# A change to a kernel

A Trainium2 kernel in raw Bass for eight cores. Each change is traced through the code before it is run; then its result is given, and at the end why.

## The inputs

From the reference program:

~~~python
D_MODEL = 1024
BATCH = 8
SEQ = 2048
DEPTH = 1
MLA_HEADS = D_MODEL // 128
QK_NOPE_DIM = 64
QK_ROPE_DIM = 32
V_HEAD_DIM = 64
Q_LORA_RANK = 3 * D_MODEL // 8
KV_LORA_RANK = D_MODEL // 4
MLA_WIDTH = MLA_HEADS * V_HEAD_DIM
CONV_CHANNELS = D_MODEL - MLA_WIDTH
CONV_WIDTH = 31
ROPE_THETA = 10000.0
Q_BLOCK = 128
N_EXPERTS = 16
CAPACITY_FACTOR = 2
D_FF_EXPERT = 2 * D_MODEL
IN_COLS = Q_LORA_RANK + KV_LORA_RANK + QK_ROPE_DIM + 2 * CONV_CHANNELS
DEEPNORM_ALPHA = (2.0 * DEPTH) ** 0.25
DEEPNORM_BETA = (8.0 * DEPTH) ** -0.25
LN_EPS = 1e-5
RMS_EPS = 1e-6
def setup_inputs(seed: int = 0) -> dict:
    key = jax.random.key(seed)
    ks = jax.random.split(key, 24)
    f32 = jnp.float32
    L = DEPTH
    def nrm(k, shape, scale):
        return jax.random.normal(k, shape, f32) * scale
    def gain(k, shape):
        return 1.0 + 0.02 * jax.random.normal(k, shape, f32)
    x = jax.random.normal(ks[0], (BATCH, SEQ, D_MODEL), f32)
    offsets = jax.random.randint(ks[1], (BATCH, 1), 0, 64, dtype=jnp.int32)
    positions = jnp.arange(SEQ, dtype=jnp.int32)[None, :] + offsets
    return {
        "x": x,
        "positions": positions,
        "emb_ln_g": gain(ks[2], (D_MODEL,)),
        "emb_ln_b": nrm(ks[3], (D_MODEL,), 0.02),
        "w_in": nrm(ks[4], (L, D_MODEL, IN_COLS), D_MODEL ** -0.5),
        "q_norm_g": gain(ks[5], (L, Q_LORA_RANK)),
        "w_qb": nrm(ks[6], (L, Q_LORA_RANK, MLA_HEADS * (QK_NOPE_DIM + QK_ROPE_DIM)), Q_LORA_RANK ** -0.5),
        "kv_norm_g": gain(ks[7], (L, KV_LORA_RANK)),
        "w_kvb": nrm(ks[8], (L, KV_LORA_RANK, MLA_HEADS * (QK_NOPE_DIM + V_HEAD_DIM)), KV_LORA_RANK ** -0.5),
        "conv_w": nrm(ks[9], (L, CONV_WIDTH, CONV_CHANNELS), CONV_WIDTH ** -0.5),
        "conv_b": nrm(ks[10], (L, CONV_CHANNELS), 0.02),
        "conv_ln_g": gain(ks[11], (L, CONV_CHANNELS)),
        "conv_ln_b": nrm(ks[12], (L, CONV_CHANNELS), 0.02),
        "w_o": nrm(ks[13], (L, MLA_WIDTH + CONV_CHANNELS, D_MODEL), D_MODEL ** -0.5 * DEEPNORM_BETA),
        "ln1_g": gain(ks[14], (L, D_MODEL)),
        "ln1_b": nrm(ks[15], (L, D_MODEL), 0.02),
        "w_router": nrm(ks[16], (L, D_MODEL, N_EXPERTS), D_MODEL ** -0.5),
        "w_gate": nrm(ks[17], (L, N_EXPERTS, D_MODEL, D_FF_EXPERT), D_MODEL ** -0.5),
        "w_up": nrm(ks[18], (L, N_EXPERTS, D_MODEL, D_FF_EXPERT), D_MODEL ** -0.5),
        "w_down": nrm(ks[19], (L, N_EXPERTS, D_FF_EXPERT, D_MODEL), D_FF_EXPERT ** -0.5 * DEEPNORM_BETA),
        "ln2_g": gain(ks[20], (L, D_MODEL)),
        "ln2_b": nrm(ks[21], (L, D_MODEL), 0.02),
    }
~~~

## The kernel

This version passes the check below. Parts that the changes do not touch are left out, as marked.

~~~python
import contextlib
import numpy as np
import ml_dtypes
import concourse.bass as bass
import concourse.mybir as mybir
from concourse.bass_utils import run_bass_kernel_spmd
F32 = mybir.dt.float32
BF16 = mybir.dt.bfloat16
I32 = mybir.dt.int32
AF = mybir.ActivationFunctionType
ALU = mybir.AluOpType
AX = mybir.AxisListType
S = 2048
D = 1024
NT = 16
H = 8
E = 16
CAP = 256
FF = 2048
ALPHA = float(2.0 ** 0.25)
LN_EPS = 1e-5
RMS_EPS = 1e-6
SCALE = float(96.0 ** -0.5)
PI = float(np.pi)
TWO_PI = float(2.0 * np.pi)
NBIS = 28
FG = 512
NCH = FF // FG
FPC = FG // 128
NWB = 5
PRE = [c for c in range(7, E * NCH) if c % 3 == 1]
class Arena:
    LO = 16512
    HI = 229344
    def __init__(self, nc):
        self.nc = nc
        self.free = [(self.LO, self.HI)]
        self.pending = []
        self.n = 0
        self.live = {}
    def alloc(self, name, shape, dtype, top=False):
        esz = 2 if dtype == BF16 else 4
        nbytes = esz
        for d_ in shape[1:]:
            nbytes *= d_
        nbytes = (nbytes + 63) // 64 * 64
        order = list(enumerate(self.free))
        for i, (lo, hi) in order[::-1] if top else order:
            if hi - lo >= nbytes:
                if top:
                    self.free[i] = (lo, hi - nbytes)
                    lo = hi - nbytes
                else:
                    self.free[i] = (lo + nbytes, hi)
                self.n += 1
                t = self.nc.alloc_sbuf_tensor_at("%s_%d" % (name, self.n), list(shape), dtype, offset=lo)
                self.live[id(t)] = (lo, lo + nbytes)
                return t
        raise RuntimeError("SBUF arena out of memory for %s (%d bytes) free=%s" % (name, nbytes, self.free))
# ... lines 60 to 65 stand in the diff
        out = []
        for lo, hi in segs:
            if lo == hi:
                continue
            if out and out[-1][1] == lo:
                out[-1] = (out[-1][0], hi)
            else:
                out.append((lo, hi))
        self.free = out
def build():
    nc = bass.Bass("TRN2", target_bir_lowering=False)
    ar = Arena(nc)
    st = contextlib.ExitStack()
    def sem(name):
        return st.enter_context(nc.semaphore(name))
    def din(name, shape, dtype=F32):
        return nc.dram_tensor(name, list(shape), dtype, kind="ExternalInput").ap()
    x_d = din("x", [S, D])
    pos_d = din("pos", [128, 512], I32)
    g0pk_d = din("emb_ln_g_pk", [128, 8])
    b0pk_d = din("emb_ln_b_pk", [128, 8])
    g0_d = din("emb_ln_g", [128, D])
    b0_d = din("emb_ln_b", [128, D])
    w_in_d = din("w_in", [D, 1696])
    qg_d = din("q_norm_g", [128, 3])
    wqb_d = din("w_qb", [384, 768])
    kvg_d = din("kv_norm_g", [128, 2])
    wkvb_d = din("w_kvb", [256, 1024])
    cw_d = din("conv_w", [128, 4 * 31])
    cb_d = din("conv_b", [128, 4])
    clg_d = din("conv_ln_g", [128, 4])
    clb_d = din("conv_ln_b", [128, 4])
    wo_d = din("w_o", [D, D])
    g1_d = din("ln1_g", [128, D])
    b1_d = din("ln1_b", [128, D])
    wr_d = din("w_router", [D, E])
    g1pk_d = din("ln1_g_pk", [128, 8])
    b1pk_d = din("ln1_b_pk", [128, 8])
    wgu_d = din("w_gu", [E * NCH, 128, 16 * FG])
    wd_d = din("w_down", [E * NCH, 128, FPC * D])
    g2_d = din("ln2_g", [128, D])
    b2_d = din("ln2_b", [128, D])
    c_identf_d = din("c_identf", [128, 128])
    c_identb_d = din("c_identb", [128, 128], BF16)
    c_iota_d = din("c_iota", [128, 256])
    c_ustr_d = din("c_ustr", [128, 128], BF16)
    c_invf_d = din("c_invf", [128, 1])
    c_tp_d = din("c_tp", [128, NT * 2], BF16)
    c_gmat_d = din("c_gmat", [128, 128])
    out_d = nc.dram_tensor("out", [S, D], F32, kind="ExternalOutput").ap()
    macc = nc.dram_tensor("moe_acc", [S, D], F32).ap()
    wgu_s = nc.dram_tensor("w_gu_bf16", [len(PRE), 128, 16 * FG], BF16).ap()
    wd_s = nc.dram_tensor("w_down_bf16", [len(PRE), 128, FPC * D], BF16).ap()
    psum = nc.alloc_psum_tensor("ps", [128, 4096], F32)
    psum_b = psum.bitcast(BF16)
    pst = [psum[:, i * 1024:(i + 1) * 1024] for i in range(4)]
    def bank(i):
        return psum[:, i * 512:(i + 1) * 512]
    def bankb(i):
        return psum_b[:, i * 1024:(i + 1) * 1024]
    def gate(e, ends):
        for s_, v_ in ends:
            e.wait_ge(s_, v_)
    def ln_tiles(nm, nrot):
        return [dict(st=ar.alloc(nm + "st", [128, 2, 6], F32), mv=ar.alloc(nm + "mv", [128, 2], F32), sd=ar.alloc(nm + "sd", [128, 1], F32),
                     rs=ar.alloc(nm + "rs", [128, 1], F32), nm=ar.alloc(nm + "nm", [128, 1], F32)) for _ in range(nrot)]
    def ln_free(lst):
        for d_ in lst:
            ar.release(d_["st"], d_["mv"], d_["sd"], d_["rs"], d_["nm"])
# ... lines 135 to 144 left out
    epsln = ar.alloc("epsln", [128, 1], F32)
# ... lines 146 to 165 left out
    sig = [ar.alloc("sig", [128, 512], F32) for _ in range(2)]
# ... lines 167 to 172 left out
    rsc = [ar.alloc("rsc", [128, 512], F32) for _ in range(2)]
    NR1 = 8
    NHB = 4
    xta = [ar.alloc("xt", [128, D], F32) for _ in range(NR1)]
    hb = [ar.alloc("hb", [128, D], BF16) for _ in range(NHB)]
    stA = [ar.alloc("stA", [128, 2, 6], F32) for _ in range(2)]
# ... lines 179 to 185 left out
    def cast_chunks(e, lo, hi):
        for i in range(lo, hi):
# ... lines 188 to 196 left out
    ld_row = [sem("ld_row%d" % i) for i in range(NR1)]
    def row_loads(passes, p):
        return 16 * sum(len(range(p, NT, ring)) for ring in passes if p < ring)
# ... lines 200 to 203 left out
    dve_dg = sem("dve_Dg")
# ... lines 205 to 219 left out
    def sp_s0(e):
# ... lines 221 to 230 left out
        for t in range(4, NR1):
            e.dma_start(out=xta[t][:], in_=x_d[t * 128:(t + 1) * 128, :]).then_inc(ld_xa[t], 16)
        for t in range(NR1, NR1 + 4):
            p = t % NR1
            e.wait_ge(dve_hb, t - NR1 + 1)
# ... lines 236 to 241 left out
        for t in range(NR1 + 4, NT):
            p = t % NR1
            e.wait_ge(dve_hb, t - NR1 + 1)
# ... lines 245 to 257 left out
    def pool_s0(e):
        e.memset(epsln[:], LN_EPS).then_inc(pool_c, 1)
# ... lines 260 to 266 left out
        e.wait_ge(ld_xa[(NT - 1) % NR1], 16 * ((NT - 1) // NR1 + 1))
# ... lines 268 to 274 left out
    def dve_s0(e):
        def stats(t):
            p = t % NR1
            e.wait_ge(ld_xa[p], 16 * (t // NR1 + 1))
            if t >= 2:
                e.wait_ge(dve_ag, t - 1)
            e.bn_stats(out=stA[t % 2][:, 0, :], in_=xta[p][:, 0:512])
            e.bn_stats(out=stA[t % 2][:, 1, :], in_=xta[p][:, 512:1024]).then_inc(dve_st, 1)
            e.wait_ge(dve_st, t + 1)
            e.bn_aggr(out=mvA[:, t, :], in_=stA[t % 2][:]).then_inc(dve_ag, 1)
        def apply(b):
# ... lines 286 to 288 left out
            for t in range(4 * b, 4 * b + 4):
                if t >= NHB:
                    e.wait_ge(pe_tr, t - NHB + 1)
                e.tensor_scalar(out=hb[t % NHB][:], in0=xta[t % NR1][:], scalar1=rsA[:, t:t + 1], scalar2=nmA[:, t:t + 1], op0=ALU.mult, op1=ALU.add).then_inc(dve_hb, 1)
        def glu(it):
            b, m = divmod(it, 4)
            e.wait_ge(act_sig, it + 1)
            e.tensor_tensor(out=hcp[:, m, 15 + b * 512:15 + (b + 1) * 512], in0=bank((it % 2) * 2), in1=sig[it % 2][:], op=ALU.mult).then_inc(dve_hcp, 1)
        def diag(m):
            e.tensor_tensor(out=Dg[:, m * 31:(m + 1) * 31, :], in0=identb[:].unsqueeze(1).to_broadcast([128, 31, 128]),
                            in1=cw[:, m * 31:(m + 1) * 31].unsqueeze(2).to_broadcast([128, 31, 128]), op=ALU.mult).then_inc(dve_dg, 1)
# ... lines 300 to 311 left out
        for i, shift in enumerate((0.0, PI / 2.0)):
            n = 2 + 10 * i
            e.wait_ge(dve_rr, n)
            e.tensor_scalar(out=rt0[:], in0=ang[:], scalar1=shift, scalar2=1.0 / TWO_PI, op0=ALU.add, op1=ALU.mult).then_inc(dve_rr, 1)
# ... lines 316 to 321 left out
            e.tensor_scalar(out=rt1[:], in0=ang[:], scalar1=shift, scalar2=None, op0=ALU.add).then_inc(dve_rr, 1)
            e.wait_ge(dve_rr, n + 4)
            e.scalar_tensor_tensor(out=rt1[:], in0=rt0[:], scalar=-TWO_PI, in1=rt1[:], op0=ALU.mult, op1=ALU.add).then_inc(dve_rr, 1)
# ... lines 325 to 327 left out
            e.scalar_tensor_tensor(out=rt1[:], in0=rt0[:], scalar=-TWO_PI, in1=rt1[:], op0=ALU.mult, op1=ALU.add).then_inc(dve_rr, 1)
# ... lines 329 to 331 left out
            e.scalar_tensor_tensor(out=rt1[:], in0=rt0[:], scalar=TWO_PI, in1=rt1[:], op0=ALU.mult, op1=ALU.add).then_inc(dve_rr, 1)
# ... lines 333 to 349 left out
    def act_s0(e):
        def rstd(b):
            e.wait_ge(dve_ag, 4 * b + 4)
            e.activation(out=sdA[:, 4 * b:4 * b + 4], in_=mvA[:, 4 * b:4 * b + 4, 1], func=AF.Ln, bias=epsln[:], scale=1.0).then_inc(act_ln, 1)
            e.wait_ge(act_ln, b + 1)
            e.activation(out=rsA[:, 4 * b:4 * b + 4], in_=sdA[:, 4 * b:4 * b + 4], func=AF.Exp, scale=-0.5).then_inc(act_rs, 1)
        def evac(b):
            e.wait_ge(pe_tr, 4 * b + 4)
            for k in range(8):
                e.activation(out=hT[:, k, b * 512:(b + 1) * 512], in_=bankb(4 + k // 2)[:, (k % 2) * 512:(k % 2 + 1) * 512], func=AF.Identity, bias=b0pk[:, k:k + 1], scale=g0pk[:, k:k + 1]).then_inc(act_hT, 1)
        def sigm(it):
            e.wait_ge(pe_glu, it + 1)
            if it >= 2:
                e.wait_ge(dve_hcp, it - 1)
            e.activation(out=sig[it % 2][:], in_=bank((it % 2) * 2 + 1), func=AF.Sigmoid).then_inc(act_sig, 1)
# ... lines 365 to 382 left out
    def pe_s0(e):
# ... lines 384 to 392 left out
        def glu(it):
            b, m = divmod(it, 4)
            pa = (it % 2) * 2
            if m == 0:
                e.wait_ge(act_hT, 8 * b + 8)
            if it >= 2:
                e.wait_ge(dve_hcp, it - 1)
# ... lines 400 to 415 left out
    ar.release(rt1, rti, *rsc, pos_i, invf, wc, *xta, *hb, *stA, mvA, sdA, g0pk, b0pk, *sig)
    ar.flush()
    convT = ar.alloc("convT", [128, 4, S], BF16, top=True)
    yc = [ar.alloc("yc", [128, 4, 512], F32) for _ in range(2)]
    ysq = [ar.alloc("ysq", [128, 512], F32) for _ in range(2)]
    cmean = [ar.alloc("cmean", [128, 512], F32) for _ in range(2)]
    cm2 = [ar.alloc("cm2", [128, 512], F32) for _ in range(2)]
    crstd = [ar.alloc("crstd", [128, 512], F32) for _ in range(2)]
    ctmp = [ar.alloc("ctmp", [128, 512], F32) for _ in range(2)]
# ... lines 425 to 433 left out
    def pool_s1(e):
        gate(e, end_s0)
# ... lines 436 to 440 left out
    def pe_s1(e):
        gate(e, end_s0)
        e.wait_ge(pool_edge, 2)
        e.wait_ge(pool_c, 4)
        for i in range(17):
            if i < 16:
                b, m = divmod(i, 4)
                if i < 4:
                    e.wait_ge(dve_dg, i + 1)
# ... lines 450 to 463 left out
    def act_s1(e):
        gate(e, end_s0)
        e.wait_ge(ld_conv, 48)
        for i in range(19):
            if i < 16:
# ... lines 469 to 472 left out
                e.activation(out=yc[b % 2][:, m, :], in_=bank(i % 2), func=AF.Identity, bias=cb[:, m:m + 1], scale=1.0)
                if i >= 2:
                    e.wait_ge(pe_stat, i - 1)
                e.activation(out=ysq[i % 2][:], in_=bank(i % 2), func=AF.Square, bias=cb[:, m:m + 1], scale=1.0).then_inc(act_ysq, 1)
            if i >= 6 and (i - 6) % 4 == 0:
                b = (i - 6) // 4
                e.wait_ge(dve_nb, 3 * b + 3)
                e.activation(out=crstd[b % 2][:], in_=cm2[b % 2][:], func=AF.Ln, bias=epsln[:], scale=1.0).then_inc(act_cln, 1)
                e.wait_ge(act_cln, b + 1)
                e.activation(out=crstd[b % 2][:], in_=crstd[b % 2][:], func=AF.Exp, scale=-0.5).then_inc(act_crs, 1)
                for m in range(4):
                    n = 4 * b + m
                    e.wait_ge(pool_cm, n + 1)
                    e.activation(out=convT[:, m, b * 512:(b + 1) * 512], in_=ctmp[m % 2][:], func=AF.Silu, bias=clb[:, m:m + 1], scale=clg[:, m:m + 1]).then_inc(act_silu, 1)
    def dve_s1(e):
        gate(e, end_s0)
        for m in range(2, 4):
            e.tensor_tensor(out=Dg[:, m * 31:(m + 1) * 31, :], in0=identb[:].unsqueeze(1).to_broadcast([128, 31, 128]),
                            in1=cw[:, m * 31:(m + 1) * 31].unsqueeze(2).to_broadcast([128, 31, 128]), op=ALU.mult).then_inc(dve_dg, 1)
# ... lines 492 to 509 left out
        for b in range(4):
# ... lines 511 to 517 left out
            e.scalar_tensor_tensor(out=cm2[pb][:], in0=bank(s1 + 1), scalar=1.0 / 512.0, in1=cm2[pb][:], op0=ALU.mult, op1=ALU.subtract).then_inc(dve_nb, 1)
            for m in range(4):
# ... lines 520 to 522 left out
                e.tensor_tensor(out=ctmp[m % 2][:], in0=yc[pb][:, m, :], in1=cmean[pb][:], op=ALU.subtract).then_inc(dve_sub, 1)
    end_s1 = [(act_silu, 16), (pe_stat, 16), (dve_sub, 16), (pool_cm, 16), (dve_wp, 25)]
    ar.release(wq_f, wkv_f, qg, kvg, hcp, cw, cb, clg, clb, Dg, *yc, *ysq, *cmean, *cm2, *crstd, *ctmp)
# ... lines 526 to 532 left out
    cqn = [ar.alloc("cqn", [128, 3, 512], BF16) for _ in range(2)]
    ckvn = [ar.alloc("ckvn", [128, 2, 512], BF16) for _ in range(2)]
    sqq = [ar.alloc("sqq", [128, 512], F32) for _ in range(3)]
# ... lines 536 to 567 left out
    def pool_s2(e):
        gate(e, end_s1)
# ... lines 570 to 574 left out
    def pe_s2(e):
        gate(e, end_s1)
# ... lines 577 to 670 left out
    def act_s2(e):
        gate(e, end_s1)
        def latent(b, c):
# ... lines 674 to 679 left out
            e.activation(out=(cqb[:, c, :] if c < 3 else ckvb[:, c - 3, :]), in_=bank(n % 2), func=AF.Copy)
# ... lines 681 to 684 left out
            e.activation(out=sqq[c % 3][:], in_=bank(n % 2), func=AF.Square).then_inc(act_sq, 1)
        def rms_q(b):
            e.wait_ge(pe_ss, 2 * b + 1)
            e.activation(out=rq[:], in_=bank(2), func=AF.Ln, bias=epsrms[:], scale=1.0 / 384.0).then_inc(act_rl, 1)
            e.wait_ge(act_rl, 2 * b + 1)
            e.activation(out=rq[:], in_=rq[:], func=AF.Exp, scale=-0.5).then_inc(act_rq, 1)
        def rms_k(b):
            e.wait_ge(pe_ss, 2 * b + 2)
            e.activation(out=rk[:], in_=bank(2), func=AF.Ln, bias=epsrms[:], scale=1.0 / 256.0).then_inc(act_rl, 1)
            e.wait_ge(act_rl, 2 * b + 2)
            e.activation(out=rk[:], in_=rk[:], func=AF.Exp, scale=-0.5).then_inc(act_rk, 1)
        def pair_q(b, p):
            bs = slice(b * 512, (b + 1) * 512)
            e.wait_ge(pe_q, 4 * b + p + 1)
            e.activation(out=qT[0:64, 2 * p, bs], in_=bank(6 + p % 2)[0:64, :], func=AF.Copy).then_inc(act_q, 1)
            e.activation(out=qT[64:128, 2 * p + 1, bs], in_=bank(6 + p % 2)[64:128, :], func=AF.Copy).then_inc(act_q, 1)
        for st_ in range(5):
# ... lines 702 to 719 left out
            if d >= 0:
                ds = slice(d * 512, (d + 1) * 512)
                for p in range(4):
                    e.wait_ge(pe_k, 4 * d + p + 1)
                    e.activation(out=kT[0:64, 2 * p, ds], in_=bank(6 + p % 2)[0:64, :], func=AF.Copy).then_inc(act_k, 1)
                for tt in range(4):
                    t = 4 * d + tt
                    e.wait_ge(pe_v, t + 1)
                    e.activation(out=vaug[:, t, :, 0:64], in_=bank(vbank[tt]).rearrange("p (h c) -> p h c", c=64), func=AF.Copy).then_inc(act_v, 1)
    def dve_s2(e):
        gate(e, end_s1)
# ... lines 731 to 743 left out
        def rope_q(b, g):
            rope_mul(b, g)
            r = rope_event(b, g)
            for q in range(4):
                h = 4 * g + (1, 3, 0, 2)[q]
                qs = slice(q * 32, (q + 1) * 32)
                e.tensor_tensor(out=qT[qs, h, b * 512:(b + 1) * 512], in0=t1[qs, :], in1=t2[qs, :], op=ALU.add).then_inc(dve_ra, 1)
        def rope_k(b):
# ... lines 752 to 754 left out
            e.tensor_tensor(out=kR[:], in0=t1[:], in1=t2[:], op=ALU.add).then_inc(dve_ra, 1)
# ... lines 756 to 758 left out
        def presum_a(b):
# ... lines 760 to 762 left out
            e.tensor_tensor(out=sqa[:], in0=sqq[0][:], in1=sqq[1][:], op=ALU.add).then_inc(dve_ps, 1)
        def presum_b(b):
            e.wait_ge(act_sq, 5 * b + 3)
            e.wait_ge(dve_ps, 3 * b + 1)
            e.tensor_tensor(out=sqa[:], in0=sqa[:], in1=sqq[2][:], op=ALU.add).then_inc(dve_ps, 1)
        def presum_k(b):
            e.wait_ge(act_sq, 5 * b + 5)
            e.wait_ge(pe_ss, 2 * b + 1)
            e.tensor_tensor(out=sqa[:], in0=sqq[0][:], in1=sqq[1][:], op=ALU.add).then_inc(dve_ps, 1)
# ... lines 772 to 803 left out
    ar.release(hT, wl, wlr, cqb, ckvb, *cqn, *ckvn, *sqq, sqa, rq, rk, t1, t2, kR, cosT, sinT, Wqn, Wqr, Wk2, Wv)
# ... lines 805 to 810 left out
    ptb = [ar.alloc("ptb", [128, UPG * 512], BF16) for _ in range(NPB)]
    rec = [ar.alloc("rec", [128, 4], F32) for _ in range(2)]
    wo = ar.alloc("wo", [128, 8, D], BF16)
    NXE = 11
    xs = [ar.alloc("xs", [128, D], F32) for _ in range(NXE)]
    g0 = ar.alloc("g0", [128, D], F32)
    g1 = ar.alloc("g1", [128, D], F32)
    b1 = ar.alloc("b1", [128, D], F32)
    bhl = ar.alloc("bhl", [64, D], BF16)
    wr = ar.alloc("wr", [128, 8, E], F32)
    wrg = ar.alloc("wrg", [128, 8, E], F32)
    g1pk = ar.alloc("g1pk", [128, 8], F32)
    b1pk = ar.alloc("b1pk", [128, 8], F32)
    b0x = xs[NXE - 1]
# ... lines 825 to 841 left out
    def pe_s3(e):
        gate(e, end_s2)
# ... lines 844 to 864 left out
    def pool_s3(e):
        gate(e, end_s2)
        e.dma_start(out=wo[:], in_=wo_d.rearrange("(k p) f -> p k f", p=128)).then_inc(ld_wo, 16)
        for dst, src in ((g0, g0_d), (b0x, b0_d), (g1, g1_d), (b1, b1_d), (g1pk, g1pk_d), (b1pk, b1pk_d)):
            e.dma_start(out=dst[:], in_=src).then_inc(ld_s5, 16)
        e.dma_start(out=wr[:], in_=wr_d.rearrange("(k p) f -> p k f", p=128)).then_inc(ld_s5, 16)
        for t in range(NXE):
            if t == NXE - 1:
# ... lines 873 to 877 left out
    def act_s3(e):
        gate(e, end_s2)
        for i in range(NGR):
# ... lines 881 to 883 left out
            e.activation(out=ptb[i % NPB][:, 0:len(group_units(i)) * 512], in_=score_tile(i), func=AF.Exp, scale=SCALE).then_inc(act_p, 1)
    def scaled_x(e, t):
        if t < NXE:
            e.wait_ge(ld_xe[t // 4], 16 * len(range(t // 4 * 4, min(t // 4 * 4 + 4, NXE))))
        else:
            e.wait_ge(ld_row[t - NR1], row_loads((NR1,), t - NR1) + 16)
        e.tensor_scalar(out=xs[t][:], in0=xs[t][:], scalar1=rsA[:, t:t + 1], scalar2=nmA[:, t:t + 1], op0=ALU.mult, op1=ALU.add).then_inc(dve_xn, 1)
        e.wait_ge(dve_xn, t + 1)
        e.tensor_tensor(out=xs[t][:], in0=xs[t][:], in1=g0[:], op=ALU.mult).then_inc(dve_xg, 1)
    def dve_s3(e):
        gate(e, end_s2)
        for g in range(32):
# ... lines 896 to 903 left out
            if g == 8:
# ... lines 905 to 910 left out
                e.tensor_tensor(out=bhl[32:64, :], in0=b0x[32:64, :], in1=bhl[32:64, :], op=ALU.subtract).then_inc(dve_p5, 1)
            if g == 10:
                e.tensor_scalar(out=g1[:], in0=g1[:], scalar1=ALPHA, scalar2=None, op0=ALU.mult).then_inc(dve_p5, 1)
                e.tensor_scalar(out=b1[:], in0=b1[:], scalar1=ALPHA, scalar2=None, op0=ALU.mult).then_inc(dve_p5, 1)
                for k in range(8):
                    e.tensor_scalar(out=wrg[:, k, :], in0=wr[:, k, :], scalar1=g1pk[:, k:k + 1], scalar2=None, op0=ALU.mult).then_inc(dve_p5, 1)
            if g >= 9 and g % 2 == 1 and (g - 9) // 2 < NXE:
                scaled_x(e, (g - 9) // 2)
    end_s3 = [(dve_o, 32), (pe_pv, NGR), (act_p, NGR)]
    ar.release(qT, kT, vaug, *ptb, *rec)
    ar.flush()
    h1b = ar.alloc("h1b", [128, NT, D], BF16)
    wgu = [ar.alloc("wgu", [128, 2, 8, FG], BF16)]
    wdb = [ar.alloc("wdb", [128, FPC, D], BF16)]
    xs = xs + [ar.alloc("xs", [128, D], F32) for _ in range(NT - NXE)]
    NAT = 4
    attnT = [ar.alloc("attnT", [128, 4, 128], BF16) for _ in range(NAT)]
    aff = ar.alloc("aff", [128, NT, E], F32)
    bcol = ar.alloc("bcol", [E, 1], F32)
    o32 = ar.alloc("o32", [64, 128], BF16)
    h1T = [ar.alloc("h1T", [128, D], F32) for _ in range(2)]
    lgT = [ar.alloc("lgT", [E, 128], F32) for _ in range(2)]
    smx = [ar.alloc("smx", [128, 1], F32) for _ in range(2)]
    nmx = [ar.alloc("nmx", [128, 1], F32) for _ in range(2)]
    ssum = [ar.alloc("ssum", [128, 1], F32) for _ in range(2)]
    srec = [ar.alloc("srec", [128, 1], F32) for _ in range(2)]
    sex = [ar.alloc("sex", [128, E], F32) for _ in range(2)]
    NRL = 4
    lnC = ln_tiles("lnC", NRL)
# ... lines 940 to 968 left out
    def load_up(e, c):
        s = c % NWB
        e.dma_start(out=wgu[s][:].rearrange("p u k f -> p (u k f)"), in_=wgu_d[c]).then_inc(ld_gu[s], 16)
    def load_down(e, c):
        s = c % NWB
        e.dma_start(out=wdb[s][:].rearrange("p j d -> p (j d)"), in_=wd_d[c]).then_inc(ld_dn[s], 16)
# ... lines 975 to 977 left out
    def sp_s5(e):
        gate(e, end_s3)
        for t in range(NXE, NT):
            e.dma_start(out=xs[t][:], in_=x_d[t * 128:(t + 1) * 128, :]).then_inc(ld_row[t - NR1], 16)
        for t in range(NT):
            e.wait_ge(pool_r, 2 * t + 2)
            e.dma_start(out=macc[t * 128:(t + 1) * 128, :], in_=xs[t][:]).then_inc(st_macc, 16)
    def pool_s5(e):
        gate(e, end_s3)
# ... lines 987 to 989 left out
        for t in range(NT):
# ... lines 991 to 994 left out
            e.tensor_tensor(out=xs[t][:], in0=xs[t][:], in1=b1[:], op=ALU.add).then_inc(pool_r, 1)
    def pe_s5(e):
        gate(e, end_s3)
# ... lines 998 to 1035 left out
        for k in range(8):
            i_ = e.matmul(bank(7)[0:E, 0:1], lhsT=wr[:, k, :], rhs=b1pk[:, k:k + 1], start=(k == 0), stop=(k == 7))
# ... lines 1038 to 1052 left out
    def act_s5(e):
        gate(e, end_s3)
        def copy_attn(t):
# ... lines 1056 to 1058 left out
            e.activation(out=attnT[t % NAT][:], in_=bankb(6)[:, 0:512].rearrange("p (k c) -> p k c", c=128), func=AF.Copy).then_inc(act_at, 1)
        copy_attn(0)
        e.wait_ge(dve_bc, 1)
        for w in range(NT + 3):
# ... lines 1063 to 1065 left out
            if t >= 0:
# ... lines 1067 to 1069 left out
                e.activation(out=lgT[t % 2][:], in_=bank(7)[0:E, 0:128], func=AF.Identity, bias=bcol[:], scale=1.0).then_inc(act_lg, 1)
            t = w
            if t < NT:
                T = lnC[t % NRL]
                e.wait_ge(dve_cag, t + 1)
                e.activation(out=T["sd"][:], in_=T["mv"][:, 1:2], func=AF.Ln, bias=epsln[:], scale=1.0).then_inc(act_cl, 1)
                e.wait_ge(act_cl, t + 1)
                e.activation(out=T["rs"][:], in_=T["sd"][:], func=AF.Exp, scale=-0.5).then_inc(act_crs5, 1)
                e.wait_ge(dve_cnm, t + 1)
                e.activation(out=xs[t][:], in_=xs[t][:], func=AF.Identity, bias=T["nm"][:], scale=T["rs"][:]).then_inc(act_zn, 1)
                e.wait_ge(act_zn, t + 1)
                e.activation(out=h1b[:, t, :], in_=xs[t][:], func=AF.Copy).then_inc(act_h1b, 1)
            t = w - 2
            if 0 <= t < NT:
# ... lines 1084 to 1086 left out
                e.activation(out=h1T[t % 2][:], in_=pst[2][:], func=AF.Copy).then_inc(act_h1T, 1)
            t = w - 3
            if t >= 0:
# ... lines 1090 to 1092 left out
                e.activation(out=sex[t % 2][:], in_=bank(7)[:, 128:128 + E], func=AF.Exp, bias=nmx[t % 2][:], scale=1.0).then_inc(act_se, 1)
    def dve_s5(e):
        gate(e, end_s3)
        e.wait_ge(pe_brow, 1)
        e.tensor_copy(out=bcol[:], in_=bank(7)[0:E, 0:1]).then_inc(dve_bc, 1)
        def finish_softmax(t):
            p = t % 2
            e.wait_ge(act_se, t + 1)
            e.tensor_reduce(out=ssum[p][:], in_=sex[p][:], axis=AX.X, op=ALU.add).then_inc(dve_sm, 1)
# ... lines 1102 to 1104 left out
            e.tensor_scalar(out=aff[:, t, :], in0=sex[p][:], scalar1=srec[p][:], scalar2=None, op0=ALU.mult).then_inc(dve_aff, 1)
        for w in range(NT + 4):
            t = w
            if t < NT:
                T = lnC[t % NRL]
                if t < NT - NXE:
                    scaled_x(e, NXE + t)
                for half in range(2):
# ... lines 1113 to 1116 left out
                    e.tensor_tensor(out=xs[t][:, hs], in0=xs[t][:, hs], in1=bank(2 * (t % 2) + half), op=ALU.add).then_inc(dve_z, 1)
# ... lines 1118 to 1120 left out
                e.bn_stats(out=T["st"][:, 0, :], in_=xs[t][:, 0:512])
                e.bn_stats(out=T["st"][:, 1, :], in_=xs[t][:, 512:1024]).then_inc(dve_cst, 1)
                e.wait_ge(dve_cst, t + 1)
                e.bn_aggr(out=T["mv"][:], in_=T["st"][:]).then_inc(dve_cag, 1)
            if w >= 4:
                finish_softmax(w - 4)
            if t < NT:
                e.wait_ge(act_crs5, t + 1)
                e.scalar_tensor_tensor(out=T["nm"][:], in0=T["mv"][:, 0:1], scalar=-1.0, in1=T["rs"][:], op0=ALU.mult, op1=ALU.mult).then_inc(dve_cnm, 1)
# ... lines 1130 to 1137 left out
    ar.release(rsA, nmA, attn_tok, *attnT, convT, wo, wr, wrg, g0, g1, b1, bcol, bhl, o32, *xs, *h1T, *lgT, *smx, *nmx, *ssum, *srec, *sex)
    ln_free(lnC)
    ar.flush()
    wgu = wgu + [ar.alloc("wgu", [128, 2, 8, FG], BF16) for _ in range(NWB - 1)]
    wdb = wdb + [ar.alloc("wdb", [128, FPC, D], BF16) for _ in range(NWB - 1)]
    A8 = ar.alloc("A8", [128, 256], F32)
    junk = [ar.alloc("junk", [128, 256], F32) for _ in range(3)]
# ... lines 1145 to 1155 left out
    posm = ar.alloc("posm", [128, NT * E], F32)
    ahl = ar.alloc("ahl", [128, NT * E, 4], BF16)
# ... lines 1158 to 1162 left out
    def load_precast(e, c):
        s = c % NWB
        i = PRE.index(c)
        e.dma_start(out=wgu[s][:].rearrange("p u k f -> p (u k f)"), in_=wgu_s[i]).then_inc(ld_pg[s], 16)
        e.dma_start(out=wdb[s][:].rearrange("p j d -> p (j d)"), in_=wd_s[i]).then_inc(ld_pg[s], 16)
    def nth_of_slot(c):
        return len([b for b in range(c % NWB, c + 1, NWB) if (b in PRE) == (c in PRE)])
    def sp_s6(e):
        gate(e, end_s5)
        e.wait_ge(precast, 32 * len(PRE))
    def pool_s6(e):
        gate(e, end_s5)
        for c in range(1, NWB):
            load_chunk(e, c)
    def dve_s6(e):
        gate(e, end_s5)
        for h in range(2):
            e.tensor_copy(out=affp[:, h, :].rearrange("p (e g) -> p e g", g=8), in_=aff[:, h::2, :].rearrange("p g e -> p e g")).then_inc(dve_tk, 1)
# ... lines 1181 to 1189 left out
        for i in range(1, NRD + 1):
# ... lines 1191 to 1193 left out
            for j in range(3):
                e.tensor_scalar(out=junk[j][:], in0=A8[:], scalar1=cand[:, j:j + 1], scalar2=None, op0=ALU.is_ge, op1=ALU.add, accum_out=cnt[:, j:j + 1]).then_inc(dve_tk, 1)
# ... lines 1196 to 1198 left out
            e.tensor_scalar(out=ge3[:], in0=bank(1 + i % 2)[:, 0:3], scalar1=float(CAP) - 0.5, scalar2=None, op0=ALU.is_ge, op1=ALU.add, accum_out=nge[:]).then_inc(dve_tk, 1)
            e.wait_ge(dve_tk, n + 5)
            e.scalar_tensor_tensor(out=thr[:], in0=nge[:], scalar=step, in1=thr[:], op0=ALU.mult, op1=ALU.add).then_inc(dve_tk, 1)
            e.wait_ge(dve_tk, n + 6)
            e.tensor_scalar(out=cand[:], in0=jvec[:], scalar1=step * 0.25, scalar2=thr[:], op0=ALU.mult, op1=ALU.add).then_inc(dve_tk, 1)
# ... lines 1204 to 1210 left out
        affv = aff[:].rearrange("p t e -> p (t e)")
        e.wait_ge(ld_tk, 32)
        e.tensor_copy(out=ahl[:, :, 0], in_=affv).then_inc(dve_tk, 1)
        e.wait_ge(dve_tk, n + 4)
        e.tensor_tensor(out=ahl[:, :, 1], in0=affv, in1=ahl[:, :, 0], op=ALU.subtract).then_inc(dve_tk, 1)
        e.tensor_copy(out=ahl[:].rearrange("p (t e) c -> p t e c", e=E)[:, :, :, 2:4], in_=tp[:].unsqueeze(2).to_broadcast([128, NT, E, 2])).then_inc(dve_tk, 1)
        e.wait_ge(pe_tk, NRD + 3)
        e.scalar_tensor_tensor(out=posm[:], in0=bank(5)[:, 0:NT * E], scalar=1.0, in1=mask_tok[:], op0=ALU.add, op1=ALU.mult).then_inc(dve_tk, 1)
        e.wait_ge(dve_tk, n + 7)
        e.tensor_scalar(out=posm[:], in0=posm[:], scalar1=-1.0, scalar2=None, op0=ALU.add).then_inc(dve_tk, 1)
    def pe_s6(e):
        gate(e, end_s5)
# ... lines 1223 to 1240 left out
    ar.release(A8, *junk, gmat, cand, jvec, thr, cnt, cnt2, ge3, nge, gmatb, mask8, mask_tok, tp, affp)
    ar.flush()
    Pm = [ar.alloc("Pm", [128, NT, CAP], BF16) for _ in range(2)]
    NIX = 4
    NYG = 5
    gate_w = [ar.alloc("gate", [128, 2], F32) for _ in range(NIX)]
    gi = [ar.alloc("gi", [128, 8], F32) for _ in range(NIX)]
    idxf = [ar.alloc("idxf", [128, 2], F32) for _ in range(NIX)]
    idxi = [ar.alloc("idxi", [128, 2], I32) for _ in range(NIX)]
    xgT = ar.alloc("xgT", [128, 8, CAP], BF16)
    yg = [ar.alloc("yg", [128, D], F32) for _ in range(NYG)]
    sa = [ar.alloc("sa", [128, CAP], F32) for _ in range(2)]
    actT = [ar.alloc("actT", [128, CAP], BF16) for _ in range(4)]
# ... lines 1254 to 1257 left out
    pe_ga = sem("pe_gather")
# ... lines 1259 to 1266 left out
    def pe_s7(e):
        gate(e, end_s6)
        def slots(x):
# ... lines 1270 to 1273 left out
            for ct in range(2):
                for t in range(NT):
                    i_ = e.matmul(mb[:, ct * 4:ct * 4 + 4], lhsT=Pm[x % 2][:, t, ct * 128:(ct + 1) * 128], rhs=ahl[:, t * E + x, :], start=(t == 0), stop=(t == NT - 1))
            i_.then_inc(pe_gt, 1)
        def gather(x):
            for dk in range(8):
# ... lines 1280 to 1284 left out
                for t in range(NT):
                    i_ = e.matmul(mb[:, 0:CAP], lhsT=h1b[:, t, dk * 128:(dk + 1) * 128], rhs=Pm[x % 2][:, t, :], start=(t == 0), stop=(t == NT - 1))
                i_.then_inc(pe_ga, 1)
        def gateup(x, ft):
# ... lines 1289 to 1302 left out
            for k in range(8):
                e.matmul(gb[:, 0:CAP], lhsT=wgu[s][:, 0, k, j * 128:(j + 1) * 128], rhs=xgT[:, k, :], start=(k == 0), stop=(k == 7))
            for k in range(8):
                i_ = e.matmul(gb[:, CAP:2 * CAP], lhsT=wgu[s][:, 1, k, j * 128:(j + 1) * 128], rhs=xgT[:, k, :], start=(k == 0), stop=(k == 7))
            i_.then_inc(pe_gu, 1)
        def down(x, ft):
# ... lines 1309 to 1317 left out
            for ct in range(2):
                for dh in range(2):
                    i_ = e.matmul(pst[ct][:, dh * 512:(dh + 1) * 512], lhsT=actT[n % 4][:, ct * 128:(ct + 1) * 128], rhs=wdb[s][:, j, dh * 512:(dh + 1) * 512], start=(ft == 0), stop=(ft == NT - 1))
# ... lines 1321 to 1325 left out
                gateup(x, ft)
                if ft >= SKEW:
                    down(x, ft - SKEW)
            if x + 1 < E:
                slots(x + 1)
            for ft in range(NT - SKEW, NT):
                down(x, ft)
            if x + 1 < E:
                gather(x + 1)
    def act_s7(e):
        gate(e, end_s6)
        for x in range(E):
            for dk in range(8):
                e.wait_ge(pe_ga, 8 * x + dk + 1)
                e.activation(out=xgT[:, dk, :], in_=bank(6 + (9 * x + 1 + dk) % 2)[:, 0:CAP], func=AF.Identity, bias=b1pk[:, dk:dk + 1], scale=g1pk[:, dk:dk + 1]).then_inc(act_xg, 1)
            for ft in range(NT):
                n = x * NT + ft
                e.wait_ge(pe_gu, n + 1)
                if n >= 2:
                    e.wait_ge(dve_at, n - 1)
                e.activation(out=sa[ft % 2][:], in_=bank(4 + ft % 2)[:, 0:CAP], func=AF.Silu).then_inc(act_sa, 1)
            e.wait_ge(pe_d, NT * (x + 1))
            e.wait_ge(dve_ix, 3 * (x + 1))
            for ct in range(2):
                n = 2 * x + ct
                if n >= NYG:
                    e.wait_ge(scat, 32 * ((n - NYG) // 2 + 1))
                e.activation(out=yg[n % NYG][:], in_=pst[ct][:], func=AF.Copy, scale=gate_w[x % NIX][:, ct:ct + 1]).then_inc(act_y, 1)
    def dve_s7(e):
        gate(e, end_s6)
        def onehot(x, t):
            if t == 0 and x >= 2:
                e.wait_ge(pe_ga, 8 * (x - 1))
            e.tensor_scalar(out=Pm[x % 2][:, t, :], in0=iota_c[:], scalar1=posm[:, t * E + x:t * E + x + 1], scalar2=None, op0=ALU.is_equal).then_inc(dve_pm, 1)
        def slot_index(x):
            q = x % NIX
            if x >= NIX:
                e.wait_ge(act_y, 2 * (x - NIX + 1))
                e.wait_ge(scat, 32 * (x - NIX + 1))
            e.wait_ge(pe_gt, x + 1)
            e.tensor_copy(out=gi[q][:], in_=bank(6 + (9 * x) % 2)[:, 0:8]).then_inc(dve_gi, 1)
            giv = gi[q][:].rearrange("p (c f) -> p c f", f=4)
            e.wait_ge(dve_gi, x + 1)
            e.tensor_tensor(out=gate_w[q][:], in0=giv[:, :, 0], in1=giv[:, :, 1], op=ALU.add).then_inc(dve_ix, 1)
            e.scalar_tensor_tensor(out=idxf[q][:], in0=giv[:, :, 2], scalar=128.0, in1=giv[:, :, 3], op0=ALU.mult, op1=ALU.add).then_inc(dve_ix, 1)
            e.wait_ge(dve_ix, 3 * x + 2)
            e.tensor_copy(out=idxi[q][:], in_=idxf[q][:]).then_inc(dve_ix, 1)
        for t in range(NT):
            onehot(0, t)
        slot_index(0)
        for x in range(E):
            for ft in range(NT):
                n = x * NT + ft
                e.wait_ge(act_sa, n + 1)
                if n >= 4:
                    e.wait_ge(pe_d, n - 3)
                e.tensor_tensor(out=actT[n % 4][:], in0=bank(4 + ft % 2)[:, CAP:2 * CAP], in1=sa[ft % 2][:], op=ALU.mult).then_inc(dve_at, 1)
                if x + 1 < E:
# ... lines 1384 to 1394 stand in the diff
            for g in range(NCH):
                c = x * NCH + g
                if c + NWB < E * NCH and c + NWB not in PRE:
                    e.wait_ge(pe_d, FPC * (c + 1))
                    load_chunk(e, c + NWB)
            e.wait_ge(act_y, 2 * x + 2)
            e.wait_ge(dve_ix, 3 * (x + 1))
            if x >= 1:
                e.wait_ge(scat, 32 * x)
            for ct in range(2):
# ... lines 1405 to 1491 stand in the diff
        sp_s6(e)
        sp_s7(e)
        sp_s8(e)
    def pool_program(e):
        pool_s0(e)
        pool_s1(e)
        pool_s2(e)
        pool_s3(e)
# ... lines 1500 to 1506 stand in the diff
        pe_s2(e)
        pe_s3(e)
        pe_s5(e)
        pe_s6(e)
        pe_s7(e)
    def act_program(e):
        act_s0(e)
        act_s1(e)
        act_s2(e)
        act_s3(e)
        act_s5(e)
        act_s7(e)
        act_s8(e)
    def dve_program(e):
        dve_s0(e)
        dve_s1(e)
        dve_s2(e)
        dve_s3(e)
        dve_s5(e)
        dve_s6(e)
        dve_s7(e)
        dve_s8(e)
    with st:
        sp_program(nc.sync)
        pool_program(nc.gpsimd)
        act_program(nc.scalar)
        dve_program(nc.vector)
        pe_program(nc.tensor)
    return nc
def _consts():
    bf = ml_dtypes.bfloat16
    ident = np.eye(128, dtype=np.float32)
    iota = np.broadcast_to(np.arange(256, dtype=np.float32)[None, :], (128, 256)).copy()
    ustr = np.triu(np.ones((128, 128), dtype=np.float32), k=1)
    half = 16
    invf = (np.float32(10000.0) ** (-np.arange(half, dtype=np.float32) / np.float32(half))).astype(np.float32)
    invf = np.concatenate([invf] * 8).reshape(128, 1)
    tp = np.zeros((128, 16, 2), dtype=np.float32)
    tp[:, :, 0] = np.arange(16, dtype=np.float32)[None, :]
    tp[:, :, 1] = np.arange(128, dtype=np.float32)[:, None]
    return {
        "c_identf": ident, "c_identb": ident.astype(bf), "c_iota": iota,
        "c_ustr": ustr.astype(bf), "c_invf": invf, "c_tp": tp.reshape(128, 32).astype(bf), "c_gmat": np.kron(np.eye(16, dtype=np.float32), np.ones((8, 8), dtype=np.float32)),
    }
def _bc(v):
    return np.ascontiguousarray(np.broadcast_to(np.asarray(v, dtype=np.float32).reshape(1, -1), (128, v.size)))
def _pk(v, k):
    return np.ascontiguousarray(np.asarray(v, dtype=np.float32).reshape(k, 128).T)
def _pack_gu(wg, wu):
    out = np.empty((E, NCH, 128, 2, 8, FG), np.float32)
    out[:, :, :, 0] = wg.reshape(E, 8, 128, NCH, FG).transpose(0, 3, 2, 1, 4)
    out[:, :, :, 1] = wu.reshape(E, 8, 128, NCH, FG).transpose(0, 3, 2, 1, 4)
    return out.reshape(E * NCH, 128, 16 * FG)
def _pack_down(wd):
    return np.ascontiguousarray(wd.reshape(E, NCH, FPC, 128, D).transpose(0, 1, 3, 2, 4)).reshape(E * NCH, 128, FPC * D)
_CACHE = {}
def make_in_maps(inputs, cores):
    f = lambda a: np.ascontiguousarray(np.asarray(a))
# ... lines 1565 to 1580 left out
    for c in cores:
# ... lines 1582 to 1584 left out
        maps.append(m)
    return maps
def kernel(**inputs):
# ... lines 1588 to 1590 left out
    cores = list(range(8))
# ... lines 1592 to 1595 left out
~~~

## The check

Each version is built for the chip and then run in the instruction-level simulator with its race detector on. The run must end, and the outputs must be finite and agree with the reference within bounds. A version can fail by a data race, a semaphore race, a deadlock, NaN or inf, wrong values, a read of memory that it has not written, or a refusal by the build. The simulator fills memory that was never written with NaN and refuses most reads of bytes that still belong to an earlier tile. The race detector takes semaphore waits and drains, with what follows from them, as order. Queue order serves between TensorE's matmuls and transposes, except in the row-tile case below; on another engine it does not order a compute instruction's write after an earlier compute instruction's read, whatever the distance. It also counts as data races, when nothing orders them, two engines on one PSUM bank and 32-partition quadrant, reads included; two matmuls from different row tiles of one tiling mode into one bank and quadrant; and two Pool instructions in which different Q7 cores both read or both write the same 16 partitions, the cores being counted from each operand's start partition. A wait on an engine's compute instruction covers its earlier compute instructions. Most reads of SBUF or PSUM bytes last written under another tensor's name are refused, padding included.

## Change 1, to the kernel above

~~~diff
--- before.py
+++ after.py
@@ -60,6 +60,21 @@
     def release(self, *tiles):
         for t in tiles:
             self.pending.append(self.live.pop(id(t)))
+    def over(self, name, shape, dtype, tiles):
+        spans = sorted(self.live.pop(id(t)) for t in tiles)
+        for (a0, a1), (b0, b1) in zip(spans, spans[1:]):
+            assert a1 == b0
+        lo, hi = spans[0][0], spans[-1][1]
+        nbytes = 2 if dtype == BF16 else 4
+        for d_ in shape[1:]:
+            nbytes *= d_
+        assert lo + nbytes <= hi
+        if lo + nbytes < hi:
+            self.pending.append((lo + nbytes, hi))
+        self.n += 1
+        t = self.nc.alloc_sbuf_tensor_at("%s_%d" % (name, self.n), list(shape), dtype, offset=lo)
+        self.live[id(t)] = (lo, lo + nbytes)
+        return t
     def flush(self):
         segs = sorted(self.free + self.pending)
         self.pending = []
@@ -1384,11 +1399,16 @@
                     onehot(x + 1, ft)
             if x + 1 < E:
                 slot_index(x + 1)
+    gb2 = ar.over("gb2", [128, 2, D], F32, [Pm[0]])
+    ld_g2 = sem("ld_g2")
     def sp_s7(e):
         for c in PRE:
             if c >= NWB:
                 e.wait_ge(pe_d, FPC * (c - NWB + 1))
                 load_precast(e, c)
+        e.wait_ge(pe_ga, 8 * (E - 1))
+        e.dma_start(out=gb2[:, 0, :], in_=g2_d).then_inc(ld_g2, 16)
+        e.dma_start(out=gb2[:, 1, :], in_=b2_d).then_inc(ld_g2, 16)
     def pool_s7(e):
         gate(e, end_s6)
         for x in range(E):
@@ -1405,87 +1425,82 @@
                 e.indirect_dma_start(out=macc, out_offset=bass.IndirectOffsetOnAxis(ap=idxi[x % NIX][:, ct:ct + 1], axis=0),
                                      in_=yg[(2 * x + ct) % NYG][:], in_offset=None, bounds_check=S - 1, oob_is_err=True, compute_op=ALU.add).then_inc(scat, 16)
     end_s7 = [(scat, 16 * 2 * E), (dve_ix, 3 * E), (dve_at, NT * E), (act_y, 2 * E), (pe_d, NT * E)]
-    ar.release(h1b, *Pm, *gate_w, *gi, *idxf, *idxi, xgT, *yg, *sa, *actT, *wgu, *wdb, posm, ahl, aff, g1pk, b1pk)
+    ar.release(h1b, Pm[1], *gate_w, *gi, *idxf, *idxi, xgT, *yg, *sa, *actT, *wgu, *wdb, posm, ahl, aff, g1pk, b1pk)
     ar.flush()
-    g2 = ar.alloc("g2", [128, D], F32)
-    b2 = ar.alloc("b2", [128, D], F32)
-    NR7 = 6
-    rt = [ar.alloc("rt", [128, D], F32) for _ in range(NR7)]
-    ot = [ar.alloc("ot", [128, D], F32) for _ in range(NR7)]
-    lnD = ln_tiles("lnD", NR7)
-    ld_g2 = sem("ld_g2")
+    rt = [ar.alloc("rt", [128, D], F32) for _ in range(NT)]
+    sq = [ar.alloc("sq", [128, D], F32) for _ in range(2)]
+    lnD = ln_tiles("lnD", NT)
     ld_rt = ld_row
-    st_out = [sem("st_out%d" % i) for i in range(NR7)]
+    st_out = sem("st_out")
     dve_dst = sem("dve_dstats")
     dve_dag = sem("dve_daggr")
-    dve_dnm = sem("dve_dnmr")
+    dve_dg = sem("dve_dgain")
     dve_ot = sem("dve_out")
+    act_dms = sem("act_dmoments")
     act_dln = sem("act_dln")
     act_drs = sem("act_drstd")
-    act_dxn = sem("act_dxn")
-    pool_dg = sem("pool_dgain")
+    def rt_landed(t):
+        p = t % NR1
+        return row_loads((NR1,), p) + (16 if p + NR1 >= NXE else 0) + 16 * (t // NR1 + 1)
+    def on_dve(t):
+        return t % 3 == 0
+    def nth_on_act(t):
+        return len([u for u in range(t + 1) if not on_dve(u)])
     def sp_s8(e):
         gate(e, end_s7)
-        e.dma_start(out=g2[:], in_=g2_d).then_inc(ld_g2, 16)
-        e.dma_start(out=b2[:], in_=b2_d).then_inc(ld_g2, 16)
-        for t in range(NR7):
-            e.dma_start(out=rt[t][:], in_=macc[t * 128:(t + 1) * 128, :]).then_inc(ld_rt[t], 16)
         for t in range(NT):
-            p = t % NR7
+            if t >= NR1:
+                e.wait_ge(ld_rt[t - NR1], rt_landed(t - NR1))
+            e.dma_start(out=rt[t][:], in_=macc[t * 128:(t + 1) * 128, :]).then_inc(ld_rt[t % NR1], 16)
+        for t in range(NT):
             e.wait_ge(dve_ot, t + 1)
-            e.dma_start(out=out_d[t * 128:(t + 1) * 128, :], in_=ot[p][:]).then_inc(st_out[p], 16)
-            if t + NR7 < NT:
-                e.dma_start(out=rt[p][:], in_=macc[(t + NR7) * 128:(t + NR7 + 1) * 128, :]).then_inc(ld_rt[p], 16)
-        for p in range(NR7):
-            e.wait_ge(st_out[p], 16 * len(range(p, NT, NR7)))
-    def pool_s8(e):
-        gate(e, end_s7)
-        e.wait_ge(ld_g2, 32)
-        for t in range(NT):
-            r_ = rt[t % NR7]
-            e.wait_ge(act_dxn, t + 1)
-            e.tensor_tensor(out=r_[:], in0=r_[:], in1=g2[:], op=ALU.mult).then_inc(pool_dg, 1)
+            e.dma_start(out=out_d[t * 128:(t + 1) * 128, :], in_=rt[t][:]).then_inc(st_out, 16)
+        e.wait_ge(st_out, 16 * NT)
     def act_s8(e):
         gate(e, end_s7)
-        for it in range(NT + 1):
-            t = it
-            if t < NT:
-                T = lnD[t % NR7]
-                e.wait_ge(dve_dag, t + 1)
+        for t in range(NT):
+            T = lnD[t]
+            if on_dve(t):
+                e.wait_ge(dve_dag, t // 3 + 1)
                 e.activation(out=T["sd"][:], in_=T["mv"][:, 1:2], func=AF.Ln, bias=epsln[:], scale=1.0).then_inc(act_dln, 1)
-                e.wait_ge(act_dln, t + 1)
-                e.activation(out=T["rs"][:], in_=T["sd"][:], func=AF.Exp, scale=-0.5).then_inc(act_drs, 1)
-            t = it - 1
-            if 0 <= t < NT:
-                r_ = rt[t % NR7]
-                T = lnD[t % NR7]
-                e.wait_ge(dve_dnm, t + 1)
-                e.activation(out=r_[:], in_=r_[:], func=AF.Identity, bias=T["nm"][:], scale=T["rs"][:]).then_inc(act_dxn, 1)
+            else:
+                n = 3 * (nth_on_act(t) - 1)
+                e.wait_ge(ld_rt[t % NR1], rt_landed(t))
+                e.activation(out=sq[0][:], in_=rt[t][:], func=AF.Identity, accum_out=T["mv"][:, 0:1]).then_inc(act_dms, 1)
+                e.wait_ge(act_dms, n + 1)
+                e.activation(out=T["nm"][:], in_=T["mv"][:, 0:1], func=AF.Copy, scale=-1.0 / D).then_inc(act_dms, 1)
+                e.wait_ge(act_dms, n + 2)
+                e.activation(out=sq[1][:], in_=rt[t][:], func=AF.Square, bias=T["nm"][:], scale=1.0, accum_out=T["mv"][:, 1:2]).then_inc(act_dms, 1)
+                e.wait_ge(act_dms, n + 3)
+                e.activation(out=T["sd"][:], in_=T["mv"][:, 1:2], func=AF.Ln, bias=epsln[:], scale=1.0 / D).then_inc(act_dln, 1)
+            e.wait_ge(act_dln, t + 1)
+            e.activation(out=T["rs"][:], in_=T["sd"][:], func=AF.Exp, scale=-0.5).then_inc(act_drs, 1)
     def dve_s8(e):
         gate(e, end_s7)
         e.wait_ge(ld_g2, 32)
-        for it in range(NT + 2):
+        for it in range(NT + 3):
             t = it
-            if t < NT:
-                p = t % NR7
-                T = lnD[p]
-                e.wait_ge(ld_rt[p], row_loads((NR1,), p) + (16 if p + NR1 >= NXE else 0) + 16 * (t // NR7 + 1))
-                e.bn_stats(out=T["st"][:, 0, :], in_=rt[p][:, 0:512])
-                e.bn_stats(out=T["st"][:, 1, :], in_=rt[p][:, 512:1024]).then_inc(dve_dst, 1)
-                e.wait_ge(dve_dst, t + 1)
+            if t < NT and on_dve(t):
+                T = lnD[t]
+                e.wait_ge(ld_rt[t % NR1], rt_landed(t))
+                e.bn_stats(out=T["st"][:, 0, :], in_=rt[t][:, 0:512])
+                e.bn_stats(out=T["st"][:, 1, :], in_=rt[t][:, 512:1024]).then_inc(dve_dst, 1)
+                e.wait_ge(dve_dst, t // 3 + 1)
                 e.bn_aggr(out=T["mv"][:], in_=T["st"][:]).then_inc(dve_dag, 1)
-            t = it - 1
-            if 0 <= t < NT:
-                T = lnD[t % NR7]
-                e.wait_ge(act_drs, t + 1)
-                e.scalar_tensor_tensor(out=T["nm"][:], in0=T["mv"][:, 0:1], scalar=-1.0, in1=T["rs"][:], op0=ALU.mult, op1=ALU.mult).then_inc(dve_dnm, 1)
             t = it - 2
             if 0 <= t < NT:
-                p = t % NR7
-                e.wait_ge(pool_dg, t + 1)
-                if t >= NR7:
-                    e.wait_ge(st_out[p], 16 * (t // NR7))
-                e.tensor_tensor(out=ot[p][:], in0=rt[p][:], in1=b2[:], op=ALU.add).then_inc(dve_ot, 1)
+                T = lnD[t]
+                if on_dve(t):
+                    e.wait_ge(dve_dag, t // 3 + 1)
+                    e.scalar_tensor_tensor(out=rt[t][:], in0=rt[t][:], scalar=T["mv"][:, 0:1], in1=gb2[:, 0, :], op0=ALU.subtract, op1=ALU.mult).then_inc(dve_dg, 1)
+                else:
+                    e.wait_ge(act_dms, 3 * nth_on_act(t))
+                    e.scalar_tensor_tensor(out=rt[t][:], in0=rt[t][:], scalar=T["nm"][:], in1=gb2[:, 0, :], op0=ALU.add, op1=ALU.mult).then_inc(dve_dg, 1)
+            t = it - 3
+            if 0 <= t < NT:
+                e.wait_ge(act_drs, t + 1)
+                e.wait_ge(dve_dg, t + 1)
+                e.scalar_tensor_tensor(out=rt[t][:], in0=rt[t][:], scalar=lnD[t]["rs"][:], in1=gb2[:, 1, :], op0=ALU.mult, op1=ALU.add).then_inc(dve_ot, 1)
     def sp_program(e):
         sp_s0(e)
         sp_s5(e)
@@ -1500,7 +1515,6 @@
         pool_s5(e)
         pool_s6(e)
         pool_s7(e)
-        pool_s8(e)
     def pe_program(e):
         pe_s0(e)
         pe_s1(e)
~~~

### Trace

1. The hunks in order.
- `Arena.over`: places a new tensor over live tiles, moving their span to the new name.
- `gb2` [128, 2, D] F32 over `Pm[0]`, with `ld_g2`; `sp_s7` waits on `pe_ga`, then issues two DMAs.
- Release list: `Pm[1]` replaces `*Pm`.
- Stage 8 allocations: 16 `rt`, 2 `sq`, 16 `lnD` sets, one `st_out`; names `dve_dg` and `act_dms` added; `pool_dg`, `act_dxn`, `dve_dnm` removed.
- `sp_s8`: 16 loads over eight `ld_row` semaphores, then 16 stores.
- `pool_s8` removed; `act_s8` computes moments for two rows in three; `dve_s8` does two fused operations per row.
- `pool_program` loses `pool_s8`.

2. `over`: `Pm[0]` holds 16·256·2 = 8192 bytes per partition and `gb2` 2·1024·4 = 8192. The assertion holds with equality and nothing goes to `pending`. `Pm[0]` leaves `live` here, and the later release names only `Pm[1]`, so there is no second pop.

3. Can the `gb2` load overwrite a one-hot that is still needed? `Pm[x % 2]` makes slot 0 serve x = 0, 2, ..., 14. `e.wait_ge(pe_ga, 8 * (E - 1))` asks for 120, and `gather(x)` ends at 8x + 8, so 120 is the end of `gather(14)`. `slots(14)` comes earlier on PE, and x = 15 uses `Pm[1]`. The last DVE writer, `onehot(14, ·)`, feeds those matmuls; PE's wait on `dve_pm` is in left-out lines. The only readers of `gb2` are in `dve_s8`, after `e.wait_ge(ld_g2, 32)`, the full total of two DMAs. That closes the aliasing.

4. Can the new SP wait stall precast loads? PRE ends at c = 61, whose wait is `pe_d` ≥ 4·57 = 228, inside expert 14. `gather(14)` was issued before that expert's first `down`. The wait of 120 is met by then, and nothing on SP follows that PE needs.

5. `rt_landed`: for t = 0 it gives 32 + 0 + 16 = 48; two stage-0 loads account for the 32. For t = 3, p + 8 = 11 ≥ NXE adds the stage-5 load, giving 64. For t = 8 it is 64, after SP has waited for `rt_landed(0)` = 48 before issuing. Only one load is in flight per semaphore, so each value is unambiguous. `st_out` is waited only at 256, the sum of all stores, so no partial count matters.

6. Memory of the stage: `rt` needs 64 KiB and `sq` 8 KiB after `h1b`, `wgu`, `wdb` and the rest are released; growth is far below what is freed.

7. `act_s8`, rows t = 1, 2, 4, 5, ...: t = 1 has n = 0, t = 2 has n = 3, t = 15 is a DVE row. Each of the three steps waits for its predecessor (n+1, n+2, n+3), so accumulator, `nm` and `Ln` read finished data. `sq[0]` is rewritten at t = 2 after waits covering its earlier write, as is `sq[1]`. `accum_out` lands in SBUF, and `epsln` remains live. DVE's in-place change of `rt[t]` waits `act_dms` ≥ 3·nth, past the Square read. Identity sums give −mean through scale −1/D, and Square with scale 1/D in `Ln` gives the variance; the arithmetic agrees with LN.

8. `act_dln` and `act_drs` each rise once per t, all on ACT, so t + 1 is exact. `dve_dst` and `dve_dag` rise only on rows 0, 3, ..., 15, and t // 3 + 1 counts these.

9. Does a new name collide with an old one? The kernel already has `dve_dg = sem("dve_Dg")` in `build()`, used by `diag`, by `dve_s1` and by `pe_s1`'s `e.wait_ge(dve_dg, i + 1)`. The diff adds `dve_dg = sem("dve_dgain")` in the same scope. The stage functions are closures called only under `with st`, after every assignment. All of them therefore see the second semaphore.

10. In stages 0 and 1 this is harmless in the printed lines: producer and consumer both moved to the new semaphore. The four diagonals (m = 0..3) raise it to 4. Whether `end_s0`, built before the rebinding, contains the old object lies in left-out lines. `end_s1` does not contain it. If `end_s0` did, the old semaphore would never rise and the stage would hang; the text does not settle that.

11. In stage 8 the count starts at 4, not 0. The final operation has `e.wait_ge(dve_dg, t + 1)`, meant to follow the gain of row t. After the gain of row t the count is 4 + t + 1, so the wait for t + 1 was already met by the gain of row t − 4, or by a diagonal for t < 4. It orders nothing about row t.

12. Does another wait order gain(t) before final(t)? gain(t) is issued in iteration t + 2 and final(t) in t + 3.
- t = 0: in iteration 3, row 3 is a DVE row, and `e.wait_ge(dve_dst, 2)` waits on a `bn_stats` issued after gain(0). That covers it.
- t = 1: gain(1) is issued in iteration 3 after stats(3). Iteration 4 has no stats (4 % 3 = 1), then gain(2) waits `act_dms` ≥ 6, then final(1) waits `act_drs` ≥ 2 and `dve_dg` ≥ 2. ACT's chain for rows 1 and 2 depends on loads and on `dve_dag`, never on gain(1). Nothing covers it.
- t = 7: gain(7) is in iteration 9, after stats(9); iteration 10 has no stats, and `dve_dg` ≥ 8 is met by gain(3). Uncovered.
- t = 15: iteration 18 has no stats; `dve_dg` ≥ 16 is met by gain(11). Uncovered.

13. The unordered pair is concrete: gain(1) reads and writes `rt[1]`, and final(1) reads and writes the same 4 KiB per partition on VectorE. The check does not let queue order there place a write after an earlier read. The Trainium skill's VectorE page likewise says the drain does not make a same-engine read after write safe. One intervening operation, gain(2), may keep the values right, but final(1)'s write against gain(1)'s read stays unordered.

14. Could it count as a semaphore race? All increments of the new `dve_dg` come from VectorE in order, and PE's waits for 1..4 precede the stage-8 increments through the gates. The wait is met too early but by a determinate increment, so the data race is the report.

15. Forecast: a data race on `rt[1]` between the two fused VectorE operations, on every schedule, because the rebound `dve_dg` carries four earlier counts. A hang through `end_s0` is possible only if unprinted lines list the old semaphore, and ranks below.

Verdict before the run: it fails with a data race (chance of passing: 4 in 100).

### Result

The version failed with a data race.

~~~text
RaceCondition: Single-core race (core 0)
READ(rt_223_265) without proper synchronization with prior op WRITE(rt_223_265) which is DVE instruction #1364, but this READ is only synchronized with DVE instructions through #1362.
Prior Instruction I-6240 : DVE TensorScalarPtr out=[dt.float32@rt_223_265_set:[[1024, 128], [1, 1024]]] in=[dt.float32@rt_223_265_set:[[1024, 128], [1, 1024]], dt.float32@lnDnm_249_291_set:[[1, 128], [1, 1]], dt.float32@gb2_221_263_set:[[2048, 128], [1, 1024]]] op0=AluOpType.add reverse0=False op1=AluOpType.mult reverse1=False apply_transpose=False is_tensor_scalar_addr=False is_scalar_tensor_tensor=True is_tensor_tensor_scan=False negate_second_output=False  update:S[dve_dgain]++1
Current Instruction I-6248 : DVE TensorScalarPtr out=[dt.float32@rt_223_265_set:[[1024, 128], [1, 1024]]] in=[dt.float32@rt_223_265_set:[[1024, 128], [1, 1024]], dt.float32@lnDrs_248_290_set:[[1, 128], [1, 1]], dt.float32@gb2_221_263_set+1024:[[2048, 128], [1, 1024]]] op0=AluOpType.mult reverse0=False op1=AluOpType.add reverse1=False apply_transpose=False is_tensor_scalar_addr=False is_scalar_tensor_tensor=True is_tensor_tensor_scan=False negate_second_output=False  update:S[dve_out]++1
~~~

## Trying a fix

Steps 9, 11 and 12 found this: `rt_223`, `lnDnm_249` and `lnDrs_248` are row 1's; gain #1364 updates `dve_dgain`, while the final operation is synchronized only through #1362, row 3's second `bn_stats`. The repair needs a separately named gain semaphore that starts at zero.

~~~diff
--- before.py
+++ after.py
@@ -1435,5 +1435,5 @@
     dve_dst = sem("dve_dstats")
     dve_dag = sem("dve_daggr")
-    dve_dg = sem("dve_dgain")
+    dve_dgn = sem("dve_dgain")
     dve_ot = sem("dve_out")
     act_dms = sem("act_dmoments")
@@ -1493,12 +1493,12 @@
                 if on_dve(t):
                     e.wait_ge(dve_dag, t // 3 + 1)
-                    e.scalar_tensor_tensor(out=rt[t][:], in0=rt[t][:], scalar=T["mv"][:, 0:1], in1=gb2[:, 0, :], op0=ALU.subtract, op1=ALU.mult).then_inc(dve_dg, 1)
+                    e.scalar_tensor_tensor(out=rt[t][:], in0=rt[t][:], scalar=T["mv"][:, 0:1], in1=gb2[:, 0, :], op0=ALU.subtract, op1=ALU.mult).then_inc(dve_dgn, 1)
                 else:
                     e.wait_ge(act_dms, 3 * nth_on_act(t))
-                    e.scalar_tensor_tensor(out=rt[t][:], in0=rt[t][:], scalar=T["nm"][:], in1=gb2[:, 0, :], op0=ALU.add, op1=ALU.mult).then_inc(dve_dg, 1)
+                    e.scalar_tensor_tensor(out=rt[t][:], in0=rt[t][:], scalar=T["nm"][:], in1=gb2[:, 0, :], op0=ALU.add, op1=ALU.mult).then_inc(dve_dgn, 1)
             t = it - 3
             if 0 <= t < NT:
                 e.wait_ge(act_drs, t + 1)
-                e.wait_ge(dve_dg, t + 1)
+                e.wait_ge(dve_dgn, t + 1)
                 e.scalar_tensor_tensor(out=rt[t][:], in0=rt[t][:], scalar=lnD[t]["rs"][:], in1=gb2[:, 1, :], op0=ALU.mult, op1=ALU.add).then_inc(dve_ot, 1)
     def sp_program(e):
~~~

The gain of row t raises `dve_dgn` to exactly t + 1, so the final operation's wait now covers that gain, for both kinds of row. The diagonals return to `dve_Dg` with their counts 1 to 4. The number of semaphores and the SBUF layout do not change. The remaining risk is a fault the race hid, such as a later row, the accumulator outputs or the store of `rt[t]`; the printed waits cover each of these. Chance of passing: 93 in 100.

The patched version passed the check.

The pass confirms that a gain semaphore of its own, starting at zero, closes the race on `rt`, and no other fault showed; the patched version was not run on a chip. The patch cures the fault: the final operation now really waits for its own row's gain, which is the order that change 1 meant. It gives up no part of the change. No other printed place needs mending.

## Why change 1 failed

The deciding rule is the check's: VectorE queue order does not stand for a wait. Before the change, row t's final add waited for `pool_dg` ≥ t + 1, a count that started at zero and was raised by the Pool gain.

Whether a chip would suffer is unclear. The Trainium skill's VectorE page says the drain does not make a same-engine read after write safe, but that one intervening operation removed the staleness measured. On row 1, final(0) and gain(2) intervene.

The trace in hindsight. Steps 9, 11 and 12 decided it, and they hold.

Step 13 is false in "One intervening operation, gain(2)": final(0) follows gain(1) in iteration 3, and gain(2) comes in iteration 4, so two intervene. One alone intervenes only at row 15, where it is final(14).

Step 10 left open, on unprinted lines, whether `end_s0` holds the old semaphore. The failing run reached stage 8, so no such hang occurred. Step 14's doubt is settled too: the report is a data race. The PE wait on `dve_pm` in step 3 rested on left-out lines; the patched version keeps that aliasing and passed.

To carry over. When a change adds a semaphore variable inside one large build function whose stages are closures called at the end, search for an earlier binding of that name, and recount the new waits from the total the earlier stages leave on it.
